# A change to a kernel

A Trainium2 kernel in Tile for eight cores. Each change is traced through the code before it is run; then its result is given, and at the end why.

## The inputs

From the reference program:

~~~python
D_MODEL = 1024
BATCH = 1
SEQ = 256
DEPTH = 1
MIX_WIDTH = D_MODEL
MOBA_WIDTH = MIX_WIDTH // 2
MOBA_HEAD_DIM = 64
MOBA_HEADS = MOBA_WIDTH // MOBA_HEAD_DIM
MOBA_BLOCK = 256
MOBA_TOPK = 3
QUERY_CHUNK = 128
GDN_WIDTH = MIX_WIDTH - MOBA_WIDTH
GDN_HEAD_DIM = 128
GDN_HEADS = GDN_WIDTH // GDN_HEAD_DIM
GDN_CONV = 4
GDN_CHUNK = 64
IN_SPLITS = (MOBA_WIDTH,) * 4 + (GDN_WIDTH,) * 4 + (GDN_HEADS, GDN_HEADS)
IN_WIDTH = sum(IN_SPLITS)
RMS_EPS = 1e-6
NEG_INF = -1e30
kernel_name = "hymba_moba_gated_deltanet_sandwich"
_drawn_inputs = setup_float32
def setup_float32(seed: int = 0) -> dict:
    key = jax.random.key(0)
    ks = jax.random.split(key, 9)
    f32 = jnp.float32
    x = jax.random.normal(ks[0], (BATCH, SEQ, D_MODEL), f32)
    norm_pre_w = 1.0 + 0.05 * jax.random.normal(ks[1], (DEPTH, D_MODEL), f32)
    w_in = jax.random.normal(ks[2], (DEPTH, D_MODEL, IN_WIDTH), f32) * D_MODEL ** -0.5
    conv_w = jax.random.normal(ks[3], (DEPTH, GDN_CONV, 3 * GDN_WIDTH), f32) * GDN_CONV ** -0.5
    a_log = jnp.log(jax.random.uniform(ks[4], (DEPTH, GDN_HEADS), f32, minval=1.0, maxval=16.0))
    dt = jnp.exp(jax.random.uniform(ks[5], (DEPTH, GDN_HEADS), f32,
                                    minval=math.log(1e-3), maxval=math.log(1e-1)))
    dt_bias = dt + jnp.log(-jnp.expm1(-dt))
    gdn_norm_w = 1.0 + 0.05 * jax.random.normal(ks[6], (DEPTH, GDN_HEAD_DIM), f32)
    w_out = jax.random.normal(ks[7], (DEPTH, MIX_WIDTH, D_MODEL), f32) * MIX_WIDTH ** -0.5
    norm_post_w = 1.0 + 0.05 * jax.random.normal(ks[8], (DEPTH, D_MODEL), f32)
    return {"x": x, "norm_pre_w": norm_pre_w, "w_in": w_in, "conv_w": conv_w,
            "a_log": a_log, "dt_bias": dt_bias, "gdn_norm_w": gdn_norm_w,
            "w_out": w_out, "norm_post_w": norm_post_w}
def setup_float32(seed=0):
    import zlib
    import numpy as np
    out = dict(_drawn_inputs(seed))
    spreads = {}
    factors = {}
    for name, (base, spread) in spreads.items():
        noise = np.random.default_rng([zlib.crc32(name.encode()), seed]).standard_normal(out[name].shape)
        drawn = base * np.exp(spread * noise) if base else spread * noise
        out[name] = __import__('jax').numpy.asarray(drawn.astype(out[name].dtype))
    for name, factor in factors.items():
        out[name] = (out[name] * factor).astype(out[name].dtype)
    return out
def setup_inputs():
    return {k: jnp.asarray(v).astype(jnp.bfloat16) for k, v in setup_float32(0).items()}
~~~

## The kernel

This version passes the check below.

~~~python
import ml_dtypes
from concourse import mybir
import concourse.bass as bass
from concourse.libnrt import get_dma_mask_from_physical, logical_to_physical_core_id
from concourse.replica_groups import CoreAddress
F32 = mybir.dt.float32
BF = mybir.dt.bfloat16
FP = mybir.dt.float16
ACT = mybir.ActivationFunctionType
ALU = mybir.AluOpType
AX = mybir.AxisListType
E = mybir.EngineType
SC = 0.125
EPS = 1e-6
EPSK = EPS * SC * SC
def input_shard_spec():
    return {}
def route(arm, r):
    lg = arm.logical - arm.logical % 8 + r
    ph = logical_to_physical_core_id(lg, arm.node_id_4)
    peer = CoreAddress.from_physical(ph)
    mask = get_dma_mask_from_physical(logical_to_physical_core_id(arm.logical, arm.node_id_4), ph)
    bits = [i for i in range(16) if mask >> i & 1][:8]
    assert len(bits) == 8
    return peer.pnc, peer.rid, sum(1 << i for i in bits)
def kernel(tc, ins, outs):
    nc = tc.nc
    V, S, G, T = nc.vector, nc.scalar, nc.gpsimd, nc.tensor
    x = ins["x"][0]
    w_in = ins["w_in"][0].rearrange("(p k) n -> p k n", k=8)
    w_out = ins["w_out"][0]
    out = outs[0][0]
    with tc.sbuf_pool(name="sb", bufs=1) as sb, tc.psum_pool(name="ps", bufs=8) as ps, tc.manual_schedule(engines={E.Activation, E.PE, E.DVE, E.Pool, E.SP}):
        cnt = [0]
        def st(shape, dtype, name):
            cnt[0] += 1
            return sb.tile(shape, dtype, name=f"{name}_{cnt[0]}")
        def pt(shape, dtype=F32):
            return ps.tile(shape, dtype, name="ps", tag="ps")
        S.preload_act_table_set("natural_log_exp_and_others")
        xt = [st([128, 1024], BF, "x") for _ in range(2)]
        wpre = st([128, 8], BF, "wpre")
        for b in range(2):
            nc.sync.dma_start(out=xt[b][:], in_=x[b * 128:(b + 1) * 128])
            if b == 0:
                nc.sync.dma_start(out=wpre[:], in_=ins["norm_pre_w"][0].rearrange("(p k) -> p k", k=8))
        cw = st([48, 128], BF, "cw")
        nc.sync.dma_start(out=cw[:], in_=ins["conv_w"][0].rearrange("t (s c) -> (t s) c", c=128))
        wab = st([128, 8, 8], BF, "wab")
        nc.sync.dma_start(out=wab[:], in_=w_in[:, :, 4096:4104])
        C = {}
        idf = C["idf"] = st([128, 128], F32, "idf")
        zb = C["zb"] = st([128, 512], BF, "zb")
        V.memset(zb[:], 0.0)
        G.memset(idf[:], 0.0)
        G.affine_select(out=idf[:], in_=idf[:], pattern=[[-1, 128]], compare_op=ALU.not_equal, fill=1.0, base=0, channel_multiplier=1)
        actA = st([128, 8, 32], BF, "actA")
        actB = st([128, 8, 32], BF, "actB")
        fin = st([128, 8, 256], BF, "fin")
        ob = st([128, 256], BF, "ob")
        XR = {"q": st([128, 256], FP, "xq"), "z": st([128, 256], BF, "xz")}
        with tc.collective(replica_groups=[list(range(8))], shared_outs=[actA[:], actB[:], fin[:], XR["q"][:], XR["z"][:]], sems=8) as cc:
            rA, rB, rX, rZ, *rF = cc.sems
            ad = st([128, 2, 4], BF, "ad")
            nc.gpsimd.dma_start(out=ad[:, 0], in_=ins["a_log"].broadcast_to([128, 4]))
            nc.gpsimd.dma_start(out=ad[:, 1], in_=ins["dt_bias"].broadcast_to([128, 4]))
            gnw = C["gnw"] = st([128, 1], BF, "gnw")
            nc.gpsimd.dma_start(out=gnw[:], in_=ins["gdn_norm_w"].rearrange("o p -> p o"))
            gnw32 = C["gnw32"] = st([128, 1], F32, "gnw32")
            onef = C["onef"] = st([128, 128], F32, "onef")
            V.memset(onef[:], 1.0)
            idb = C["idb"] = st([128, 128], BF, "idb")
            V.tensor_copy(out=idb[:], in_=idf[:])
            eps = C["eps"] = st([128, 1], F32, "eps")
            V.memset(eps[:], EPS)
            hlf = C["hlf"] = st([128, 2], F32, "hlf")
            V.memset(hlf[:], -0.5)
            onh = C["onh"] = st([128, 1], FP, "onh")
            V.memset(onh[:], 1.0)
            KAP = 128.0 * 128.0 * EPS
            khi = float(ml_dtypes.bfloat16(KAP))
            rn = C["rn"] = st([128, 2, 128], BF, "rn")
            V.memset(rn[:, 0], khi)
            V.memset(rn[:, 1], KAP - khi)
            oneb = C["oneb"] = st([128, 128], BF, "oneb")
            V.memset(oneb[:], 1.0)
            e5 = C["e5"] = st([128, 1], F32, "e5")
            V.memset(e5[:], 128.0 * EPS * EPSK)
            r32 = st([128, 32], F32, "r32")
            V.tensor_reduce(out=r32[:], in_=idf[:].rearrange("p (j t) -> p t j", j=4), axis=AX.X, op=ALU.add)
            m4 = st([128, 4, 32], F32, "m4")
            V.tensor_copy(out=m4[:], in_=r32[:].unsqueeze(1).to_broadcast([128, 4, 32]))
            sl8 = st([128, 8], F32, "sl8")
            for h in range(8):
                V.memset(sl8[:, h:h + 1], 8.0 * 2.0 ** -(h + 1))
            pw = pt([128, 512])
            for i in range(5):
                T.matmul(out=pw[:], lhsT=zb[:, 0:128], rhs=zb[:], start=True, stop=True)
            pxt = [pt([128, 4, 128], BF) for _ in range(4)]
            pc = pt([128, 48], BF)
            for b in range(2):
                for k in range(8):
                    T.transpose(out=pxt[2 * b + k // 4][:, k % 4], in_=xt[b][:].rearrange("t (p k) -> t k p", k=8)[:, k], identity=idb[:])
            T.transpose(out=pc[:], in_=cw[:], identity=idb[0:48, 0:48])
            pid = nc.partition_id()
            pid = nc.s_assert_within(nc.snap(pid), 0, 7)
            hd = nc.s_assert_within(nc.snap(pid & 3), 0, 3)
            off1 = nc.s_assert_within(nc.snap(2048 + pid * 128), 2048, 2944)
            off2 = nc.s_assert_within(nc.snap(512 + pid * 128 + (pid >> 2) * 2048), 512, 3456)
            W = {nm: st([128, 8, 128], BF, "w" + nm) for nm in "12gqvz"}
            nc.scalar.dma_start(out=W["1"][:], in_=w_in[:, :, bass.ds(off1, 128)])
            nc.sync.dma_start(out=W["2"][:], in_=w_in[:, :, bass.ds(off2, 128)])
            io = st([128, 256], F32, "io")
            G.iota(io[:], pattern=[[1, 256]], base=0, channel_multiplier=0, allow_small_or_imprecise_dtypes=True)
            wout = st([128, 8, 1024], BF, "wout")
            xr = st([128, 256], BF, "xr")
            wpost = st([128, 256], BF, "wpost")
            def load_wout(i):
                nc.sync.dma_start(out=wout[:, 2 * i:2 * i + 2], in_=w_out[256 * i:256 * (i + 1)].rearrange("(c p) n -> p c n", p=128))
            def load_rest():
                nc.sync.dma_start(out=xr[:], in_=x[bass.ds(pid * 32, 32)].rearrange("t (j f) -> j t f", j=4))
                nc.sync.dma_start(out=wpost[:], in_=ins["norm_post_w"][0].rearrange("(j f) -> j f", j=4).unsqueeze(1).to_broadcast([4, 32, 256]))
            sl = st([128, 2], F32, "sl")
            V.tensor_copy(out=sl[:], in_=sl8[:].rearrange("p (h j) -> p h j", j=2)[:, bass.ds(hd, 1)].rearrange("p o j -> p (o j)"))
            bias = C["bias"] = st([128, 2, 2, 256], BF, "bias")
            C["io"], C["sl"] = io, sl
            PN = {nm: st([128, 260], FP, "pn" + nm) for nm in "12gqvz"}
            for nm in "12":
                V.memset(PN[nm][:, 0:4], 0.0)
            idh = C["idh"] = st([128, 128], FP, "idh")
            V.tensor_copy(out=idh[:], in_=idf[:])
            nidh = C["nidh"] = st([128, 128], FP, "nidh")
            V.tensor_scalar(out=nidh[:], in0=idf[:], scalar1=-1.0, scalar2=None, op0=ALU.mult)
            xT = st([128, 8, 256], BF, "xT")
            ss = st([128, 2], F32, "ss")
            scr = st([128, 1024], BF, "scr")
            for b in range(2):
                S.activation(out=scr[:], in_=xt[b][:], func=ACT.Square, accum_out=ss[:, b:b + 1])
            cwT = C["cwT"] = st([128, 2, 4], F32, "cwT")
            for b in range(2):
                for h in range(2):
                    V.tensor_tensor(out=xT[:, 4 * h:4 * h + 4, b * 128:(b + 1) * 128], in0=pxt[2 * b + h][:], in1=wpre[:, 4 * h:4 * h + 4].unsqueeze(2).to_broadcast([128, 4, 128]), op=ALU.mult)
            for i, o in ((0, pid), (1, hd + 8)):
                V.tensor_scalar(out=cwT[:, i], in0=pc[:].rearrange("p (t a) -> p t a", a=12)[:, :, bass.ds(o, 1)].rearrange("p t o -> p (t o)"), scalar1=SC, scalar2=None, op0=ALU.mult)
            rstd = st([128, 2], F32, "rstd")
            rsh = st([128, 2, 2], BF, "rsh")
            lr = st([128, 2], F32, "lr")
            S.activation(out=lr[:], in_=ss[:], func=ACT.Ln, scale=1.0 / 1024, bias=eps[:])
            S.activation(out=rsh[:, 0], in_=lr[:], func=ACT.Exp, scale=-0.5)
            S.activation(out=rstd[:], in_=lr[:], func=ACT.Exp, scale=-0.5)
            G.tensor_tensor(out=rsh[:, 1], in0=rstd[:], in1=rsh[:, 0], op=ALU.subtract)
            u1 = C["u1"] = st([128, 4, 128], BF, "u1")
            G.memset(u1[:], 1.0)
            G.affine_select(out=u1[:, 0:2], in_=u1[:, 0:2], pattern=[[0, 2], [1, 128]], compare_op=ALU.is_ge, fill=0.0, base=0, channel_multiplier=-1)
            mU = C["mU"] = st([128, 128], BF, "mU")
            G.affine_select(out=mU[:], in_=zb[:, 0:128], pattern=[[1, 128]], compare_op=ALU.is_gt, fill=-1e30, base=0, channel_multiplier=-1)
            bc = st([128, 256], F32, "bc")
            dgs = C["dgs"] = st([128, 2, 4, 128], BF, "dgs")
            pr = {}
            def make_bc():
                pb = pt([128, 256])
                for w in range(2):
                    for b in range(2):
                        T.matmul(out=pb[:, b * 128:b * 128 + 128], lhsT=rsh[:, w, b:b + 1].to_broadcast([128, 128]), rhs=idb[:], start=(w == 0 and b == 0), stop=(w == 1 and b == 1))
                S.copy(out=bc[:], in_=pb[:])
            def diag_conv(eng, si):
                for t in range(4):
                    eng.tensor_scalar(out=dgs[:, si, t], in0=idb[:], scalar1=cwT[:, si, t:t + 1], scalar2=None, op0=ALU.mult)
            def proj(nm, ks=range(8), ts=slice(0, 256)):
                if nm not in pr:
                    pr[nm] = pt([128, 256])
                for k in ks:
                    T.matmul(out=pr[nm][:, ts], lhsT=W[nm][:, k], rhs=xT[:, k, ts], start=(k == 0), stop=(k == 7))
            def norm(nm):
                V.tensor_tensor(out=PN[nm][:, 4:260], in0=pr[nm][:], in1=bc[:], op=ALU.mult)
            def keep_warm(n=512):
                p = pt([128, 512])
                T.matmul(out=p[:, 0:n], lhsT=zb[:, 0:128], rhs=zb[:, 0:n], start=True, stop=True)
            C["keep_warm"] = keep_warm
            def gates_mm(p):
                for b in range(2):
                    for k in range(8):
                        T.matmul(out=p[:, b], lhsT=xT[:, k, b * 128:(b + 1) * 128], rhs=wab[:, k], start=(k == 0), stop=(k == 7))
            cv = C["cv"] = {}
            def conv(nm, si):
                p = cv[nm] = pt([128, 256])
                for t in range(4):
                    T.matmul(out=p[:], lhsT=dgs[:, si, t], rhs=PN[nm][:, 1 + t:257 + t], start=(t == 0), stop=(t == 3))
            def sigmoid(out, in_, scale):
                S.activation(out=out, in_=in_, func=ACT.Exp, scale=-scale)
                S.activation(out=out, in_=out, func=ACT.Ln, bias=1.0)
                S.activation(out=out, in_=out, func=ACT.Exp, scale=-1.0)
            actT = st([128, 256], BF, "actT")
            a2a = "R p (S t) -> S p R t"
            pid4 = pid < 4
            pms = []
            def out_proj(act, first):
                if first:
                    pms.append(pt([128, 256]))
                pm = pms[-1]
                for c in (range(0, 4) if first else range(4, 8)):
                    for j in range(4):
                        T.matmul(out=pm[32 * j:32 * j + 32], lhsT=act[:, c], rhs=wout[:, c, 256 * j:256 * j + 256], start=(c == 0), stop=(c == 7))
            def tail():
                cc.wait_inc(rB, 16, acquire=[actB[:]])
                out_proj(actB, False)
                pm = pms[-1]
                s2 = st([128, 1], F32, "s2")
                scr2 = st([128, 256], BF, "scr2")
                S.activation(out=scr2[:], in_=pm[:], func=ACT.Square, accum_out=s2[:])
                t1 = st([128, 256], F32, "t1")
                V.tensor_tensor(out=t1[:], in0=pm[:], in1=wpost[:], op=ALU.mult)
                p2 = pt([128, 1])
                T.matmul(out=p2[:], lhsT=m4[:].rearrange("p j t -> p (j t)"), rhs=s2[:], start=True, stop=True)
                r_ = st([128, 1], F32, "r_")
                S.activation(out=r_[:], in_=p2[:], func=ACT.Ln, scale=1.0 / 1024, bias=eps[:])
                S.activation(out=r_[:], in_=r_[:], func=ACT.Exp, scale=-0.5)
                parts = [(slice(32 * j, 32 * j + 32), rF[j]) for j in range(4)]
                V.scalar_tensor_tensor(out=ob[:], in0=t1[:], scalar=r_[:], in1=xr[:], op0=ALU.mult, op1=ALU.add)
                for hp, rr in parts:
                    inc = cc.remote_dma_broadcast_einops(fin[hp], ob[hp], remote_sem=rr, repeat="R p f -> S p R f")
                for hp, rr in parts:
                    cc.wait_inc(rr, inc, acquire=[fin[hp]])
                for j in range(4):
                    nc.sync.dma_start(out=out.rearrange("(r t) f -> t r f", r=8)[:, :, 256 * j:256 * j + 256], in_=fin[32 * j:32 * j + 32])
            def send_a(src):
                assert cc.remote_dma_broadcast_einops(actA[:], src, remote_sem=rA, rearrange=a2a) == 16
            def send_b(src):
                assert cc.remote_dma_broadcast_einops(actB[:], src, remote_sem=rB, rearrange=a2a) == 16
            def wait_a():
                cc.wait_inc(rA, 16, acquire=[actA[:]])
            def send_partner(xs, zs):
                for arm in tc.SwitchCoreId([E.Pool], n=128):
                    pnc, rid, mask = route(arm, (arm.logical % 8 + 4) % 8)
                    for dst, src, sem in ((XR["q"], xs, rX), (XR["z"], zs, rZ)):
                        cc.remote_dma(dst[:], src[:], remote_sem=sem, pid=pnc, routing_id=rid, dma_engine_mask=mask)
            def wait_partner():
                for nm, sem in (("q", rX), ("z", rZ)):
                    cc.wait_inc(sem, 8, acquire=[XR[nm][:]])
            C.update(send_a=send_a, send_b=send_b, wait_a=wait_a, send_partner=send_partner, wait_partner=wait_partner, out_proj=out_proj, wout=wout, actA=actA, load_wout=load_wout, load_rest=load_rest, w_in=w_in, W=W, hd=hd, pid=pid, XR=XR, nc=nc)
            with tc.If(pid4) as cmp:
                attention(nc, st, pt, C, proj, norm, make_bc, sigmoid, conv, diag_conv, PN, actT)
                tail()
            with cmp.Else():
                pr.clear()
                gdn(nc, st, pt, C, proj, norm, make_bc, sigmoid, conv, gates_mm, diag_conv, PN, actT, rstd, ad, hd)
                tail()
def attention(nc, st, pt, C, proj, norm, make_bc, sigmoid, conv, diag_conv, PN, actT):
    V, S, G, T = nc.vector, nc.scalar, nc.gpsimd, nc.tensor
    idb, idh, bias = C["idb"], C["idh"], C["bias"]
    W, w_in = C["W"], C["w_in"]
    for nm, off in (("q", 0), ("g", 3584), ("v", 1024), ("z", 1536)):
        nc.sync.dma_start(out=W[nm][:], in_=w_in[:, :, bass.ds(C["hd"] * 128 + off, 128)])
    C["load_rest"]()
    blk = [slice(0, 128), slice(128, 256)]
    units = [(h, b) for b in range(2) for h in range(2)]
    proj("1", ts=blk[0])
    make_bc()
    proj("1", ts=blk[1])
    diag_conv(V, 0)
    norm("1")
    for h, b in units:
        n = 128 * (b + 1)
        V.tensor_scalar(out=bias[:, h, b, 0:n], in0=C["io"][:, 0:n], scalar1=C["sl"][:, h:h + 1], scalar2=None, op0=ALU.mult)
        G.affine_select(out=bias[:, h, b, 0:n], in_=bias[:, h, b, 0:n], pattern=[[-1, n]], compare_op=ALU.is_ge, fill=-1e30, base=128 * b, channel_multiplier=1)
    V.tensor_copy(out=C["gnw32"][:], in_=C["gnw"][:])
    conv("1", 0)
    proj("2")
    norm("2")
    sq = st([128, 256], F32, "sq")
    xs = st([128, 256], FP, "xs")
    sigmoid(sq[:], C["cv"]["1"][:], 1.0 / SC)
    V.tensor_tensor(out=xs[:], in0=C["cv"]["1"][:], in1=sq[:], op=ALU.mult)
    ss = []
    for h, b in units:
        n = 128 * (b + 1)
        p = pt([128, 256])
        T.matmul(out=p[:, 0:n], lhsT=idb[:], rhs=bias[:, h, b, 0:n], start=True, stop=False)
        ss.append(p)
    proj("q")
    norm("q")
    V.memset(C["wout"][0:1, 0, 0:1], 0.0)
    for i in range(2):
        C["load_wout"](i)
    for i, (h, b) in enumerate(units):
        hp = slice(64 * h, 64 * h + 64)
        n = 128 * (b + 1)
        T.matmul(out=ss[i][:, 0:n], lhsT=PN["q"][hp, 4 + 128 * b:132 + 128 * b], rhs=PN["2"][hp, 4:4 + n], start=False, stop=True)
    proj("g")
    mx = st([128, 4], F32, "mx")
    nm = st([128, 4], F32, "nm")
    sm = st([128, 4], F32, "sm")
    rs = st([128, 4], F32, "rs")
    dg = st([128, 4, 128], BF, "dg")
    Pm = [st([128, 256], BF, "Pm") for _ in range(4)]
    def rowmax(i):
        V.tensor_reduce(out=mx[:, i:i + 1], in_=ss[i][:, 0:128 * (units[i][1] + 1)], axis=AX.X, op=ALU.max)
    def expo(i):
        n = 128 * (units[i][1] + 1)
        V.tensor_scalar(out=nm[:, i:i + 1], in0=mx[:, i:i + 1], scalar1=-0.125, scalar2=None, op0=ALU.mult)
        S.activation(out=Pm[i][:, 0:n], in_=ss[i][:, 0:n], func=ACT.Exp, scale=0.125, bias=nm[:, i:i + 1], accum_out=sm[:, i:i + 1])
    rowmax(0)
    rowmax(1)
    expo(0)
    rowmax(2)
    expo(1)
    rowmax(3)
    expo(2)
    norm("g")
    expo(3)
    thz = st([128, 256], F32, "thz")
    zs = st([128, 256], BF, "zs")
    sigmoid(thz[:], PN["g"][:, 4:260], 1.0)
    proj("v")
    for i in range(4):
        V.reciprocal(out=rs[:, i:i + 1], in_=sm[:, i:i + 1])
        if i == 1:
            norm("v")
        if i % 2:
            for j in (i - 1, i):
                V.tensor_scalar(out=dg[:, j], in0=idb[:], scalar1=rs[:, j:j + 1], scalar2=None, op0=ALU.mult)
    vn = st([128, 2, 128], FP, "vn")
    pv = pt([128, 2, 128], FP)
    proj("z")
    PT = [st([128, 2, 128], BF, "PT") for _ in range(4)]
    sz = st([128, 256], BF, "sz")
    tz = st([128, 256], F32, "tz")
    V.scalar_tensor_tensor(out=zs[:], in0=thz[:], scalar=C["gnw32"][:], in1=PN["g"][:, 4:260], op0=ALU.mult, op1=ALU.mult)
    V.memset(C["wout"][0:1, 4, 0:1], 0.0)
    for i in (2, 3):
        C["load_wout"](i)
    norm("z")
    C["send_partner"](xs, zs)
    C["send_b"](C["zb"][:, 0:256])
    for i, (h, b) in enumerate(units):
        pT = pt([128, 2, 128])
        for s in range(b + 1):
            T.matmul(out=pT[:, s], lhsT=Pm[i][:, 128 * s:128 * s + 128], rhs=dg[:, i], start=True, stop=True)
        if i == 1:
            for s in range(2):
                T.transpose(out=pv[:, s], in_=PN["v"][:, 4 + s * 128:4 + (s + 1) * 128], identity=idh[:])
            S.activation(out=tz[:], in_=PN["z"][:, 4:260], func=ACT.Exp, scale=-1.0)
        S.copy(out=PT[i][:, 0:b + 1], in_=pT[:, 0:b + 1])
    for _ in range(5):
        C["keep_warm"]()
    S.activation(out=tz[:], in_=tz[:], func=ACT.Ln, bias=1.0)
    S.copy(out=vn[:], in_=pv[:])
    S.activation(out=tz[:], in_=tz[:], func=ACT.Exp, scale=-1.0)
    V.tensor_tensor(out=sz[:], in0=tz[:], in1=PN["z"][:, 4:260], op=ALU.mult)
    for b in range(2):
        o = pt([128, 128])
        for h in range(2):
            hp = slice(64 * h, 64 * h + 64)
            for s in range(b + 1):
                T.matmul(out=o[hp, :], lhsT=vn[:, s, hp], rhs=PT[2 * b + h][:, s], start=(s == 0), stop=(s == b))
        V.tensor_tensor(out=actT[:, 128 * b:128 * b + 128], in0=o[:], in1=sz[:, 128 * b:128 * b + 128], op=ALU.mult)
    C["send_a"](actT[:])
    for _ in range(6):
        C["keep_warm"]()
    C["wait_a"]()
    C["out_proj"](C["actA"], True)
    for _ in range(2):
        C["keep_warm"](256)
def gdn(nc, st, pt, C, proj, norm, make_bc, sigmoid, conv, gates_mm, diag_conv, PN, actT, rstd, ad, hd):
    V, S, G, T = nc.vector, nc.scalar, nc.gpsimd, nc.tensor
    idb, idh, nidh, u1, hlf, onh, zb, rn, oneb, e5 = (C[k] for k in ("idb", "idh", "nidh", "u1", "hlf", "onh", "zb", "rn", "oneb", "e5"))
    keep_warm, cv, XR = C["keep_warm"], C["cv"], C["XR"]
    blk = [slice(0, 128), slice(128, 256)]
    for i in range(4):
        C["load_wout"](i)
    C["load_rest"]()
    nea = st([128, 4], F32, "nea")
    S.activation(out=nea[:], in_=ad[:, 0], func=ACT.Exp)
    proj("1", ts=blk[0])
    make_bc()
    proj("1", ts=blk[1])
    pa = pt([128, 2, 8])
    gates_mm(pa)
    dgs, cwT = C["dgs"], C["cwT"]
    dth = st([128, 1], F32, "dth")
    V.tensor_copy(out=dth[:], in_=ad[:, 1, bass.ds(hd, 1)])
    nnea = st([128, 1], F32, "nnea")
    V.tensor_scalar(out=nnea[:], in0=nea[:, bass.ds(hd, 1)], scalar1=-1.0, scalar2=None, op0=ALU.mult)
    def diag(eng, si, t):
        eng.tensor_scalar(out=dgs[:, si, t], in0=idb[:], scalar1=cwT[:, si, t:t + 1], scalar2=None, op0=ALU.mult)
    for t in range(3):
        diag(V, 0, t)
    norm("1")
    y4 = st([128, 2, 2], F32, "y4")
    V.tensor_tensor(out=y4[:], in0=pa[:].rearrange("p b (a h) -> p a b h", a=2)[:, :, :, bass.ds(hd, 1)].rearrange("p a b o -> p a (b o)"), in1=rstd[:].unsqueeze(1).to_broadcast([128, 2, 2]), op=ALU.mult)
    diag(V, 0, 3)
    diag_conv(G, 1)
    C["send_a"](zb[:, 0:256])
    ay = st([128, 2], F32, "ay")
    beta = st([128, 2], F32, "beta")
    S.activation(out=ay[:], in_=y4[:, 1], func=ACT.Abs, bias=dth[:])
    S.activation(out=beta[:], in_=y4[:, 0], func=ACT.Exp, scale=-1.0)
    S.activation(out=ay[:], in_=ay[:], func=ACT.Exp, scale=-1.0)
    conv("1", 0)
    sk = st([128, 256], F32, "sk")
    S.activation(out=sk[:, blk[0]], in_=cv["1"][:, blk[0]], func=ACT.Exp, scale=-1.0 / SC)
    S.activation(out=ay[:], in_=ay[:], func=ACT.Ln, bias=1.0)
    S.activation(out=sk[:, blk[1]], in_=cv["1"][:, blk[1]], func=ACT.Exp, scale=-1.0 / SC)
    for kw in (dict(func=ACT.Ln, bias=1.0), dict(func=ACT.Exp, scale=-1.0)):
        for b in range(2):
            S.activation(out=sk[:, blk[b]], in_=sk[:, blk[b]], **kw)
    y = st([128, 2], F32, "y")
    V.tensor_scalar(out=y[:], in0=y4[:, 1], scalar1=dth[:], scalar2=0.0, op0=ALU.add, op1=ALU.max)
    V.tensor_scalar(out=y[:], in0=y[:], scalar1=nnea[:], scalar2=None, op0=ALU.mult)
    g = st([128, 2], F32, "g")
    gs = st([128, 2, 2], BF, "gs")
    V.tensor_scalar(out=beta[:], in0=beta[:], scalar1=1.0, scalar2=None, op0=ALU.add)
    V.scalar_tensor_tensor(out=g[:], in0=ay[:], scalar=nnea[:], in1=y[:], op0=ALU.mult, op1=ALU.add)
    V.scalar_tensor_tensor(out=gs[:, 0], in0=ay[:], scalar=nnea[:], in1=y[:], op0=ALU.mult, op1=ALU.add)
    V.reciprocal(out=beta[:], in_=beta[:])
    V.tensor_tensor(out=gs[:, 1], in0=g[:], in1=gs[:, 0], op=ALU.subtract)
    proj("2")
    norm("2")
    pg = pt([128, 2])
    pb = [pt([128, 128]) for _ in range(2)]
    kx = pt([128, 2, 128])
    for b in range(2):
        T.matmul(out=pb[b][:], lhsT=idb[:], rhs=C["mU"][:], start=True, stop=False)
    def gbc(out, w, b, cols, start, stop):
        T.matmul(out=out, lhsT=gs[:, w, b:b + 1].to_broadcast([128, 128]), rhs=u1[:, cols], start=start, stop=stop)
    for w in range(2):
        T.matmul(out=pg[:], lhsT=u1[:, 0], rhs=gs[:, w], start=(w == 0), stop=False)
        T.matmul(out=pg[:, 1:2], lhsT=u1[:, 2], rhs=gs[:, w, 0:1], start=False, stop=(w == 1))
        gbc(pb[0][:], w, 0, 0, False, w == 1)
        gbc(pb[1][:], w, 0, 2, False, False)
        gbc(pb[1][:], w, 1, 0, False, w == 1)
    nGc = st([128, 2], F32, "nGc")
    V.tensor_scalar(out=nGc[:], in0=pg[:], scalar1=-1.0, scalar2=None, op0=ALU.mult)
    DS = st([128, 3, 128], F32, "DS")
    for b in range(2):
        S.activation(out=DS[:, 2 * b], in_=pb[b][:], func=ACT.Exp, bias=nGc[:, b:b + 1])
    K = st([128, 256], FP, "Xk")
    k2 = st([128, 256], FP, "k2")
    for b in range(2):
        V.tensor_tensor(out=K[:, blk[b]], in0=cv["1"][:, blk[b]], in1=sk[:, blk[b]], op=ALU.mult)
    for b in range(2):
        V.tensor_tensor(out=k2[:, blk[b]], in0=K[:, blk[b]], in1=K[:, blk[b]], op=ALU.mult)
    kk = [pt([128, 128]) for _ in range(2)]
    for b in range(2):
        T.matmul(out=kk[b][:], lhsT=K[:, blk[b]], rhs=K[:, blk[b]], start=True, stop=True)
    cv["2"] = pt([128, 256])
    def conv_v(ts):
        for t in ts:
            T.matmul(out=cv["2"][:], lhsT=dgs[:, 1, t], rhs=PN["2"][:, 1 + t:257 + t], start=(t == 0), stop=(t == 3))
    conv_v((0, 1))
    psk = pt([128, 2])
    for b in range(2):
        T.matmul(out=psk[:, b:b + 1], lhsT=k2[:, blk[b]], rhs=onh[:], start=True, stop=True)
    T.matmul(out=kx[:, 0], lhsT=K[:, blk[0]], rhs=K[:, blk[1]], start=True, stop=True)
    Qm = [st([128, 128], FP, "Qm") for _ in range(2)]
    Pm = [st([128, 128], FP, "Pm") for _ in range(2)]
    sse = st([128, 2], F32, "sse")
    rc = st([128, 2], F32, "rc")
    c = st([128, 2], F32, "c")
    V.tensor_tensor(out=Qm[0][:], in0=kk[0][:], in1=DS[:, 0], op=ALU.mult)
    V.tensor_tensor(out=Qm[1][:], in0=kk[1][:], in1=DS[:, 2], op=ALU.mult)
    V.tensor_scalar(out=sse[:], in0=psk[:], scalar1=EPSK, scalar2=None, op0=ALU.add)
    V.reciprocal(out=rc[:], in_=sse[:])
    ptq = [pt([128, 128], FP) for _ in range(2)]
    for b in range(2):
        T.transpose(out=ptq[b][:], in_=Qm[b][:], identity=idh[:])
    conv_v((2, 3))
    for w in range(2):
        gbc(kx[:, 1], w, 0, 2, w == 0, False)
        gbc(kx[:, 1], w, 1, 0, False, w == 1)
    for b in range(2):
        V.tensor_scalar(out=Pm[b][:], in0=ptq[b][:], scalar1=rc[:, b:b + 1], scalar2=beta[:, b:b + 1], op0=ALU.mult, op1=ALU.mult)
    V.tensor_tensor(out=c[:], in0=beta[:], in1=rc[:], op=ALU.mult)
    nc1 = st([128, 1], F32, "nc1")
    V.tensor_scalar(out=nc1[:], in0=c[:, 1:2], scalar1=-1.0, scalar2=None, op0=ALU.mult)
    sv = st([128, 256], F32, "sv")
    S.activation(out=sv[:], in_=cv["2"][:], func=ACT.Exp, scale=-1.0 / SC)
    S.activation(out=sv[:], in_=sv[:], func=ACT.Ln, bias=1.0)
    XT = [st([128, 128], FP, "XT") for _ in range(2)]
    for b in range(2):
        G.tensor_copy(out=XT[b][:], in_=idh[:])
    Qx = st([128, 128], FP, "Qx")
    rho = st([128, 2], F32, "rho")
    G.tensor_tensor(out=rho[:], in0=sse[:], in1=hlf[:], op=ALU.pow)
    br = st([128, 2], F32, "br")
    G.tensor_tensor(out=br[:], in0=rho[:], in1=beta[:], op=ALU.mult)
    G.tensor_scalar(out=br[:], in0=br[:], scalar1=1.0 / SC, scalar2=None, op0=ALU.mult)
    for b in range(2):
        G.tensor_tensor(out=DS[:, 2 * b], in0=DS[:, 2 * b], in1=C["idf"][:], op=ALU.add)
    r = st([128, 2, 128], FP, "r")
    SQ = st([128, 3, 128], FP, "SQ")
    q2 = st([128, 256], BF, "q2")
    Q, sz = XR["q"], XR["z"]
    Xv = st([128, 256], FP, "Xv")
    nN = st([128, 128], FP, "nN")
    def update_x(it, P, dve=False):
        n = 128 - (1 << it)
        for b in range(2):
            px = pt([128, 128])
            T.matmul(out=px[0:n], lhsT=idh[:, 0:n], rhs=XT[b][:] if it else idh[:], start=True, stop=False)
            T.matmul(out=px[0:n], lhsT=P[b][:, 0:n], rhs=XT[b][:] if it else nidh[:], start=False, stop=True)
            if b and dve:
                V.tensor_copy(out=XT[b][0:n], in_=px[0:n])
            else:
                S.copy(out=XT[b][0:n], in_=px[0:n])
    Po = None
    for it in range(6):
        n = 128 - (1 << it)
        m = 128 - (2 << it)
        Pn = [st([128, 128], FP, "Pm") for _ in range(2)]
        Qn = [st([128, 128], FP, "Qm") for _ in range(2)]
        for b in range(2):
            if it < 5 or b == 1:
                pp = pt([128, 128])
                T.matmul(out=pp[:, 0:m], lhsT=Qm[b][0:n, :], rhs=Pm[b][0:n, 0:m], start=True, stop=True)
                V.tensor_scalar(out=Pn[b][:, 0:m], in0=pp[:, 0:m], scalar1=c[:, b:b + 1], scalar2=None, op0=ALU.mult)
            if it < 5 or b == 0:
                pq = pt([128, 128])
                lo = 0 if it < 5 else 64
                T.matmul(out=pq[0:m, lo:], lhsT=Pm[b][0:n, 0:m], rhs=Qm[b][0:n, lo:], start=True, stop=True)
                S.copy(out=Qn[b][0:m, lo:], in_=pq[0:m, lo:])
        if it == 0:
            S.activation(out=sv[:], in_=sv[:], func=ACT.Exp, scale=-1.0)
        if it == 2:
            S.activation(out=DS[:, 1], in_=kx[:, 1], func=ACT.Exp, bias=nGc[:, 0:1])
        if it:
            update_x(it - 1, Po, it == 2)
        if it == 1:
            V.tensor_tensor(out=Xv[:], in0=cv["2"][:], in1=sv[:], op=ALU.mult)
        if it == 2:
            pv = pt([128, 2, 128], FP)
            for b in range(2):
                T.transpose(out=pv[:, b], in_=Xv[:, blk[b]], identity=idh[:])
        if it == 3:
            V.tensor_tensor(out=r[:], in0=pv[:], in1=br[:].unsqueeze(2).to_broadcast([128, 2, 128]), op=ALU.mult)
            C["wait_partner"]()
            sq = pt([128, 3, 128])
            T.matmul(out=sq[:, 0:2].rearrange("p a t -> p (a t)"), lhsT=K[:, blk[0]], rhs=Q[:], start=True, stop=True)
            T.matmul(out=sq[:, 2], lhsT=K[:, blk[1]], rhs=Q[:, blk[1]], start=True, stop=True)
            G.tensor_tensor(out=q2[:], in0=Q[:], in1=Q[:], op=ALU.mult)
        if it == 4:
            V.tensor_tensor(out=Qx[:], in0=kx[:, 0], in1=DS[:, 1], op=ALU.mult)
        Po, Pm, Qm = Pm, Pn, Qn
    pr0 = pt([128, 128])
    T.matmul(out=pr0[64:128], lhsT=Qm[0][0:64, 64:128], rhs=r[0:64, 0], start=True, stop=True)
    pn = pt([128, 128], FP)
    T.transpose(out=pn[:], in_=Qx[:], identity=idh[:])
    update_x(5, Po)
    S.activation(out=nN[:], in_=pn[:], func=ACT.Copy, scale=nc1[:])
    V.scalar_tensor_tensor(out=r[64:128, 0], in0=pr0[64:128], scalar=c[64:128, 0:1], in1=r[64:128, 0], op0=ALU.mult, op1=ALU.add)
    pz = pt([128, 128])
    T.matmul(out=pz[:], lhsT=XT[1][:], rhs=r[:, 1], start=True, stop=False)
    pz0 = pt([128, 128])
    T.matmul(out=pz0[:], lhsT=XT[0][:], rhs=r[:, 0], start=True, stop=True)
    pe = pt([128, 128])
    T.matmul(out=pe[:], lhsT=nN[:], rhs=XT[1][:], start=True, stop=True)
    z0 = st([128, 128], FP, "z0")
    z1 = st([128, 128], FP, "z1")
    Et = st([128, 128], FP, "Et")
    V.tensor_tensor(out=SQ[:, 2], in0=sq[:, 2], in1=DS[:, 2], op=ALU.mult)
    V.tensor_copy(out=z0[:], in_=pz0[:])
    S.copy(out=Et[:], in_=pe[:])
    ps1 = pt([128, 128])
    T.matmul(out=ps1[0:64], lhsT=Pm[1][:, 0:64], rhs=SQ[:, 2], start=True, stop=True)
    for i in (0, 1):
        V.tensor_tensor(out=SQ[:, i], in0=sq[:, i], in1=DS[:, i], op=ALU.mult)
    V.tensor_tensor(out=SQ[0:64, 2], in0=ps1[0:64], in1=SQ[0:64, 2], op=ALU.add)
    o2 = [st([128, 128], BF, "o2") for _ in range(2)]
    tt = [st([128, 128], F32, "tt") for _ in range(2)]
    rb = [st([128, 128], F32, "rb") for _ in range(2)]
    po = [pt([128, 128]) for _ in range(2)]
    prr = [pt([128, 128]) for _ in range(2)]
    for b in range(2):
        for w in range(2):
            T.matmul(out=prr[b][:], lhsT=rn[:, w], rhs=q2[:, blk[b]], start=(w == 0), stop=False)
    T.matmul(out=pz[:], lhsT=Et[:], rhs=z0[:], start=False, stop=True)
    T.matmul(out=po[0][:], lhsT=z0[:], rhs=SQ[:, 0], start=True, stop=True)
    T.matmul(out=po[1][:], lhsT=z0[:], rhs=SQ[:, 1], start=True, stop=False)
    V.tensor_copy(out=z1[:], in_=pz[:])
    S.activation(out=o2[0][:], in_=po[0][:], func=ACT.Square)
    keep_warm(256)
    T.matmul(out=po[1][:], lhsT=z1[:], rhs=SQ[:, 2], start=False, stop=True)
    T.matmul(out=prr[0][:], lhsT=oneb[:], rhs=o2[0][:], start=False, stop=True)
    V.tensor_tensor(out=tt[0][:], in0=po[0][:], in1=sz[:, blk[0]], op=ALU.mult)
    S.activation(out=o2[1][:], in_=po[1][:], func=ACT.Square)
    S.activation(out=rb[0][:], in_=prr[0][:], func=ACT.Ln, scale=1.0 / 128, bias=e5[:])
    T.matmul(out=prr[1][:], lhsT=oneb[:], rhs=o2[1][:], start=False, stop=True)
    V.tensor_tensor(out=tt[1][:], in0=po[1][:], in1=sz[:, blk[1]], op=ALU.mult)
    S.activation(out=rb[1][:], in_=prr[1][:], func=ACT.Ln, scale=1.0 / 128, bias=e5[:])
    for b in range(2):
        S.activation(out=rb[b][:], in_=rb[b][:], func=ACT.Exp, scale=-0.5)
        V.tensor_tensor(out=actT[:, blk[b]], in0=tt[b][:], in1=rb[b][:], op=ALU.mult)
    C["send_b"](actT[:])
    C["wait_a"]()
    C["out_proj"](C["actA"], True)
    for _ in range(2):
        keep_warm(512)
~~~

## The check

Each version is built for the chip and then run in the instruction-level simulator with its race detector on. The run must end, and the outputs must be finite and agree with the reference within bounds. A version can fail by a data race, a semaphore race, a deadlock, NaN or inf, wrong values, a read of memory that it has not written, or a refusal by the build. The simulator fills memory that was never written with NaN and refuses most reads of bytes that still belong to an earlier tile. Tile gives a tile its slot at its first write; tiles of one tag take their slots in the order in which the code first writes them, while other ready work may be reordered; a deadlock over slots is found when the kernel is built.

## Change 1, to the kernel above

~~~diff
--- before.py
+++ after.py
@@ -237,7 +237,7 @@
             def wait_partner():
                 for nm, sem in (("q", rX), ("z", rZ)):
                     cc.wait_inc(sem, 8, acquire=[XR[nm][:]])
-            C.update(send_a=send_a, send_b=send_b, wait_a=wait_a, send_partner=send_partner, wait_partner=wait_partner, out_proj=out_proj, wout=wout, actA=actA, load_wout=load_wout, load_rest=load_rest, w_in=w_in, W=W, hd=hd, pid=pid, XR=XR, nc=nc)
+            C.update(send_a=send_a, send_b=send_b, wait_a=wait_a, send_partner=send_partner, wait_partner=wait_partner, out_proj=out_proj, wout=wout, actA=actA, load_wout=load_wout, load_rest=load_rest, w_in=w_in, W=W, hd=hd, pid=pid, XR=XR, nc=nc, pr=pr, bc=bc)
             with tc.If(pid4) as cmp:
                 attention(nc, st, pt, C, proj, norm, make_bc, sigmoid, conv, diag_conv, PN, actT)
                 tail()
@@ -264,6 +264,7 @@
         V.tensor_scalar(out=bias[:, h, b, 0:n], in0=C["io"][:, 0:n], scalar1=C["sl"][:, h:h + 1], scalar2=None, op0=ALU.mult)
         G.affine_select(out=bias[:, h, b, 0:n], in_=bias[:, h, b, 0:n], pattern=[[-1, n]], compare_op=ALU.is_ge, fill=-1e30, base=128 * b, channel_multiplier=1)
     V.tensor_copy(out=C["gnw32"][:], in_=C["gnw"][:])
+    C["send_b"](C["zb"][:, 0:256])
     conv("1", 0)
     proj("2")
     norm("2")
@@ -331,7 +332,6 @@
         C["load_wout"](i)
     norm("z")
     C["send_partner"](xs, zs)
-    C["send_b"](C["zb"][:, 0:256])
     for i, (h, b) in enumerate(units):
         pT = pt([128, 2, 128])
         for s in range(b + 1):
@@ -378,59 +378,66 @@
     gates_mm(pa)
     dgs, cwT = C["dgs"], C["cwT"]
     dth = st([128, 1], F32, "dth")
-    V.tensor_copy(out=dth[:], in_=ad[:, 1, bass.ds(hd, 1)])
     nnea = st([128, 1], F32, "nnea")
-    V.tensor_scalar(out=nnea[:], in0=nea[:, bass.ds(hd, 1)], scalar1=-1.0, scalar2=None, op0=ALU.mult)
     def diag(eng, si, t):
         eng.tensor_scalar(out=dgs[:, si, t], in0=idb[:], scalar1=cwT[:, si, t:t + 1], scalar2=None, op0=ALU.mult)
-    for t in range(3):
+    for t in range(2):
         diag(V, 0, t)
+    V.tensor_copy(out=dth[:], in_=ad[:, 1, bass.ds(hd, 1)])
+    V.tensor_scalar(out=nnea[:], in0=nea[:, bass.ds(hd, 1)], scalar1=-1.0, scalar2=None, op0=ALU.mult)
+    for t in (2, 3):
+        S.activation(out=dgs[:, 0, t], in_=idb[:], func=ACT.Copy, scale=cwT[:, 0, t:t + 1])
     norm("1")
     y4 = st([128, 2, 2], F32, "y4")
     V.tensor_tensor(out=y4[:], in0=pa[:].rearrange("p b (a h) -> p a b h", a=2)[:, :, :, bass.ds(hd, 1)].rearrange("p a b o -> p a (b o)"), in1=rstd[:].unsqueeze(1).to_broadcast([128, 2, 2]), op=ALU.mult)
-    diag(V, 0, 3)
-    diag_conv(G, 1)
+    for t in range(3):
+        diag(G, 1, t)
     C["send_a"](zb[:, 0:256])
     ay = st([128, 2], F32, "ay")
     beta = st([128, 2], F32, "beta")
     S.activation(out=ay[:], in_=y4[:, 1], func=ACT.Abs, bias=dth[:])
-    S.activation(out=beta[:], in_=y4[:, 0], func=ACT.Exp, scale=-1.0)
     S.activation(out=ay[:], in_=ay[:], func=ACT.Exp, scale=-1.0)
+    S.activation(out=ay[:], in_=ay[:], func=ACT.Ln, bias=1.0)
     conv("1", 0)
     sk = st([128, 256], F32, "sk")
     S.activation(out=sk[:, blk[0]], in_=cv["1"][:, blk[0]], func=ACT.Exp, scale=-1.0 / SC)
-    S.activation(out=ay[:], in_=ay[:], func=ACT.Ln, bias=1.0)
+    S.activation(out=beta[:], in_=y4[:, 0], func=ACT.Exp, scale=-1.0)
     S.activation(out=sk[:, blk[1]], in_=cv["1"][:, blk[1]], func=ACT.Exp, scale=-1.0 / SC)
     for kw in (dict(func=ACT.Ln, bias=1.0), dict(func=ACT.Exp, scale=-1.0)):
         for b in range(2):
             S.activation(out=sk[:, blk[b]], in_=sk[:, blk[b]], **kw)
     y = st([128, 2], F32, "y")
     V.tensor_scalar(out=y[:], in0=y4[:, 1], scalar1=dth[:], scalar2=0.0, op0=ALU.add, op1=ALU.max)
+    diag(V, 1, 3)
     V.tensor_scalar(out=y[:], in0=y[:], scalar1=nnea[:], scalar2=None, op0=ALU.mult)
     g = st([128, 2], F32, "g")
     gs = st([128, 2, 2], BF, "gs")
-    V.tensor_scalar(out=beta[:], in0=beta[:], scalar1=1.0, scalar2=None, op0=ALU.add)
     V.scalar_tensor_tensor(out=g[:], in0=ay[:], scalar=nnea[:], in1=y[:], op0=ALU.mult, op1=ALU.add)
     V.scalar_tensor_tensor(out=gs[:, 0], in0=ay[:], scalar=nnea[:], in1=y[:], op0=ALU.mult, op1=ALU.add)
-    V.reciprocal(out=beta[:], in_=beta[:])
     V.tensor_tensor(out=gs[:, 1], in0=g[:], in1=gs[:, 0], op=ALU.subtract)
-    proj("2")
-    norm("2")
     pg = pt([128, 2])
     pb = [pt([128, 128]) for _ in range(2)]
     kx = pt([128, 2, 128])
-    for b in range(2):
-        T.matmul(out=pb[b][:], lhsT=idb[:], rhs=C["mU"][:], start=True, stop=False)
     def gbc(out, w, b, cols, start, stop):
         T.matmul(out=out, lhsT=gs[:, w, b:b + 1].to_broadcast([128, 128]), rhs=u1[:, cols], start=start, stop=stop)
+    proj("2", ts=blk[0])
+    V.tensor_tensor(out=PN["2"][:, 4:132], in0=C["pr"]["2"][:, blk[0]], in1=C["bc"][:, blk[0]], op=ALU.mult)
+    V.tensor_scalar(out=beta[:], in0=beta[:], scalar1=1.0, scalar2=None, op0=ALU.add)
+    for b in range(2):
+        T.matmul(out=pb[b][:], lhsT=idb[:], rhs=C["mU"][:], start=True, stop=False)
     for w in range(2):
         T.matmul(out=pg[:], lhsT=u1[:, 0], rhs=gs[:, w], start=(w == 0), stop=False)
         T.matmul(out=pg[:, 1:2], lhsT=u1[:, 2], rhs=gs[:, w, 0:1], start=False, stop=(w == 1))
+    proj("2", ts=blk[1])
+    for w in range(2):
         gbc(pb[0][:], w, 0, 0, False, w == 1)
+    for w in range(2):
         gbc(pb[1][:], w, 0, 2, False, False)
         gbc(pb[1][:], w, 1, 0, False, w == 1)
     nGc = st([128, 2], F32, "nGc")
     V.tensor_scalar(out=nGc[:], in0=pg[:], scalar1=-1.0, scalar2=None, op0=ALU.mult)
+    V.reciprocal(out=beta[:], in_=beta[:])
+    V.tensor_tensor(out=PN["2"][:, 132:260], in0=C["pr"]["2"][:, blk[1]], in1=C["bc"][:, blk[1]], op=ALU.mult)
     DS = st([128, 3, 128], F32, "DS")
     for b in range(2):
         S.activation(out=DS[:, 2 * b], in_=pb[b][:], func=ACT.Exp, bias=nGc[:, b:b + 1])
@@ -438,20 +445,17 @@
     k2 = st([128, 256], FP, "k2")
     for b in range(2):
         V.tensor_tensor(out=K[:, blk[b]], in0=cv["1"][:, blk[b]], in1=sk[:, blk[b]], op=ALU.mult)
-    for b in range(2):
-        V.tensor_tensor(out=k2[:, blk[b]], in0=K[:, blk[b]], in1=K[:, blk[b]], op=ALU.mult)
+        G.tensor_tensor(out=k2[:, blk[b]], in0=K[:, blk[b]], in1=K[:, blk[b]], op=ALU.mult)
     kk = [pt([128, 128]) for _ in range(2)]
-    for b in range(2):
-        T.matmul(out=kk[b][:], lhsT=K[:, blk[b]], rhs=K[:, blk[b]], start=True, stop=True)
     cv["2"] = pt([128, 256])
     def conv_v(ts):
         for t in ts:
             T.matmul(out=cv["2"][:], lhsT=dgs[:, 1, t], rhs=PN["2"][:, 1 + t:257 + t], start=(t == 0), stop=(t == 3))
-    conv_v((0, 1))
+    T.matmul(out=kk[0][:], lhsT=K[:, blk[0]], rhs=K[:, blk[0]], start=True, stop=True)
+    conv_v((0,))
+    T.matmul(out=kk[1][:], lhsT=K[:, blk[1]], rhs=K[:, blk[1]], start=True, stop=True)
+    conv_v((1, 2, 3))
     psk = pt([128, 2])
-    for b in range(2):
-        T.matmul(out=psk[:, b:b + 1], lhsT=k2[:, blk[b]], rhs=onh[:], start=True, stop=True)
-    T.matmul(out=kx[:, 0], lhsT=K[:, blk[0]], rhs=K[:, blk[1]], start=True, stop=True)
     Qm = [st([128, 128], FP, "Qm") for _ in range(2)]
     Pm = [st([128, 128], FP, "Pm") for _ in range(2)]
     sse = st([128, 2], F32, "sse")
@@ -459,23 +463,27 @@
     c = st([128, 2], F32, "c")
     V.tensor_tensor(out=Qm[0][:], in0=kk[0][:], in1=DS[:, 0], op=ALU.mult)
     V.tensor_tensor(out=Qm[1][:], in0=kk[1][:], in1=DS[:, 2], op=ALU.mult)
+    ptq = [pt([128, 128], FP) for _ in range(2)]
+    T.transpose(out=ptq[0][:], in_=Qm[0][:], identity=idh[:])
+    for b in range(2):
+        T.matmul(out=psk[:, b:b + 1], lhsT=k2[:, blk[b]], rhs=onh[:], start=True, stop=True)
+    T.transpose(out=ptq[1][:], in_=Qm[1][:], identity=idh[:])
     V.tensor_scalar(out=sse[:], in0=psk[:], scalar1=EPSK, scalar2=None, op0=ALU.add)
     V.reciprocal(out=rc[:], in_=sse[:])
-    ptq = [pt([128, 128], FP) for _ in range(2)]
-    for b in range(2):
-        T.transpose(out=ptq[b][:], in_=Qm[b][:], identity=idh[:])
-    conv_v((2, 3))
+    T.matmul(out=kx[:, 0], lhsT=K[:, blk[0]], rhs=K[:, blk[1]], start=True, stop=True)
     for w in range(2):
         gbc(kx[:, 1], w, 0, 2, w == 0, False)
         gbc(kx[:, 1], w, 1, 0, False, w == 1)
     for b in range(2):
         V.tensor_scalar(out=Pm[b][:], in0=ptq[b][:], scalar1=rc[:, b:b + 1], scalar2=beta[:, b:b + 1], op0=ALU.mult, op1=ALU.mult)
     V.tensor_tensor(out=c[:], in0=beta[:], in1=rc[:], op=ALU.mult)
-    nc1 = st([128, 1], F32, "nc1")
-    V.tensor_scalar(out=nc1[:], in0=c[:, 1:2], scalar1=-1.0, scalar2=None, op0=ALU.mult)
     sv = st([128, 256], F32, "sv")
+    Xv = st([128, 256], FP, "Xv")
     S.activation(out=sv[:], in_=cv["2"][:], func=ACT.Exp, scale=-1.0 / SC)
     S.activation(out=sv[:], in_=sv[:], func=ACT.Ln, bias=1.0)
+    S.activation(out=sv[:], in_=sv[:], func=ACT.Exp, scale=-1.0)
+    S.activation(out=DS[:, 1], in_=kx[:, 1], func=ACT.Exp, bias=nGc[:, 0:1])
+    V.tensor_tensor(out=Xv[:, blk[0]], in0=cv["2"][:, blk[0]], in1=sv[:, blk[0]], op=ALU.mult)
     XT = [st([128, 128], FP, "XT") for _ in range(2)]
     for b in range(2):
         G.tensor_copy(out=XT[b][:], in_=idh[:])
@@ -485,13 +493,14 @@
     br = st([128, 2], F32, "br")
     G.tensor_tensor(out=br[:], in0=rho[:], in1=beta[:], op=ALU.mult)
     G.tensor_scalar(out=br[:], in0=br[:], scalar1=1.0 / SC, scalar2=None, op0=ALU.mult)
+    nc1 = st([128, 1], F32, "nc1")
+    G.tensor_scalar(out=nc1[:], in0=c[:, 1:2], scalar1=-1.0, scalar2=None, op0=ALU.mult)
     for b in range(2):
         G.tensor_tensor(out=DS[:, 2 * b], in0=DS[:, 2 * b], in1=C["idf"][:], op=ALU.add)
     r = st([128, 2, 128], FP, "r")
     SQ = st([128, 3, 128], FP, "SQ")
     q2 = st([128, 256], BF, "q2")
     Q, sz = XR["q"], XR["z"]
-    Xv = st([128, 256], FP, "Xv")
     nN = st([128, 128], FP, "nN")
     def update_x(it, P, dve=False):
         n = 128 - (1 << it)
@@ -519,41 +528,40 @@
                 lo = 0 if it < 5 else 64
                 T.matmul(out=pq[0:m, lo:], lhsT=Pm[b][0:n, 0:m], rhs=Qm[b][0:n, lo:], start=True, stop=True)
                 S.copy(out=Qn[b][0:m, lo:], in_=pq[0:m, lo:])
+        if it < 5:
+            update_x(it, Pm, it >= 3)
         if it == 0:
-            S.activation(out=sv[:], in_=sv[:], func=ACT.Exp, scale=-1.0)
-        if it == 2:
-            S.activation(out=DS[:, 1], in_=kx[:, 1], func=ACT.Exp, bias=nGc[:, 0:1])
-        if it:
-            update_x(it - 1, Po, it == 2)
+            V.tensor_tensor(out=Xv[:, blk[1]], in0=cv["2"][:, blk[1]], in1=sv[:, blk[1]], op=ALU.mult)
         if it == 1:
-            V.tensor_tensor(out=Xv[:], in0=cv["2"][:], in1=sv[:], op=ALU.mult)
-        if it == 2:
             pv = pt([128, 2, 128], FP)
             for b in range(2):
                 T.transpose(out=pv[:, b], in_=Xv[:, blk[b]], identity=idh[:])
+        if it in (1, 2):
+            b = it - 1
+            S.activation(out=r[:, b], in_=pv[:, b], func=ACT.Copy, scale=br[:, b:b + 1])
+        if it == 2:
+            V.tensor_tensor(out=Qx[:], in0=kx[:, 0], in1=DS[:, 1], op=ALU.mult)
+            pn = pt([128, 128], FP)
         if it == 3:
-            V.tensor_tensor(out=r[:], in0=pv[:], in1=br[:].unsqueeze(2).to_broadcast([128, 2, 128]), op=ALU.mult)
+            T.transpose(out=pn[:], in_=Qx[:], identity=idh[:])
             C["wait_partner"]()
-            sq = pt([128, 3, 128])
-            T.matmul(out=sq[:, 0:2].rearrange("p a t -> p (a t)"), lhsT=K[:, blk[0]], rhs=Q[:], start=True, stop=True)
-            T.matmul(out=sq[:, 2], lhsT=K[:, blk[1]], rhs=Q[:, blk[1]], start=True, stop=True)
+        if it == 4:
+            V.tensor_scalar(out=nN[:], in0=pn[:], scalar1=nc1[:], scalar2=None, op0=ALU.mult)
             G.tensor_tensor(out=q2[:], in0=Q[:], in1=Q[:], op=ALU.mult)
-        if it == 4:
-            V.tensor_tensor(out=Qx[:], in0=kx[:, 0], in1=DS[:, 1], op=ALU.mult)
         Po, Pm, Qm = Pm, Pn, Qn
     pr0 = pt([128, 128])
     T.matmul(out=pr0[64:128], lhsT=Qm[0][0:64, 64:128], rhs=r[0:64, 0], start=True, stop=True)
-    pn = pt([128, 128], FP)
-    T.transpose(out=pn[:], in_=Qx[:], identity=idh[:])
-    update_x(5, Po)
-    S.activation(out=nN[:], in_=pn[:], func=ACT.Copy, scale=nc1[:])
+    update_x(5, Po, True)
+    sq = pt([128, 3, 128])
+    T.matmul(out=sq[:, 2], lhsT=K[:, blk[1]], rhs=Q[:, blk[1]], start=True, stop=True)
     V.scalar_tensor_tensor(out=r[64:128, 0], in0=pr0[64:128], scalar=c[64:128, 0:1], in1=r[64:128, 0], op0=ALU.mult, op1=ALU.add)
-    pz = pt([128, 128])
-    T.matmul(out=pz[:], lhsT=XT[1][:], rhs=r[:, 1], start=True, stop=False)
     pz0 = pt([128, 128])
     T.matmul(out=pz0[:], lhsT=XT[0][:], rhs=r[:, 0], start=True, stop=True)
     pe = pt([128, 128])
     T.matmul(out=pe[:], lhsT=nN[:], rhs=XT[1][:], start=True, stop=True)
+    pz = pt([128, 128])
+    T.matmul(out=pz[:], lhsT=XT[1][:], rhs=r[:, 1], start=True, stop=False)
+    T.matmul(out=sq[:, 0:2].rearrange("p a t -> p (a t)"), lhsT=K[:, blk[0]], rhs=Q[:], start=True, stop=True)
     z0 = st([128, 128], FP, "z0")
     z1 = st([128, 128], FP, "z1")
     Et = st([128, 128], FP, "Et")
@@ -590,8 +598,9 @@
     for b in range(2):
         S.activation(out=rb[b][:], in_=rb[b][:], func=ACT.Exp, scale=-0.5)
         V.tensor_tensor(out=actT[:, blk[b]], in0=tt[b][:], in1=rb[b][:], op=ALU.mult)
+    for _ in range(2):
+        keep_warm(512)
     C["send_b"](actT[:])
     C["wait_a"]()
     C["out_proj"](C["actA"], True)
-    for _ in range(2):
-        keep_warm(512)
+    keep_warm(384)
~~~

### Trace

1. The diff in order.
- `C.update` gains `pr=pr, bc=bc`.
- Attention: `C["send_b"](C["zb"][:, 0:256])` moves from after `send_partner` to before `conv("1", 0)` (semaphore rB, buffer actB).
- gdn gates: `dth`/`nnea` move below two diags; taps 2 and 3 of `dgs[:, 0]` go to ScalarE; taps of `dgs[:, 1]` are split between GpSimd and VectorE; `beta` and `ay` steps move.
- `proj("2")` is halved, with VectorE reads of bank pr2 by half; mask and gate matmuls are reordered (pb, pg).
- `k2` goes to GpSimd; kk, cv2, psk, ptq and kx are reordered; `sv`, `DS[:, 1]` and `Xv` move up; `nc1` goes to GpSimd.
- Loop: `update_x(it, Pm, ...)` replaces `update_x(it - 1, Po, ...)`; `r` goes to ScalarE; Qx, pn and nN move; `sq` leaves the loop.
- Tail of gdn: pz is written after pe, and keep_warm moves before `send_b`.

2. New names. `pr = {}` and `bc = st(...)` both precede `C.update`. The Else branch does `pr.clear()` on the same dict, then `proj("2", ts=blk[0])` inserts key "2" before `C["pr"]["2"]` is read. `bc` is written by `make_bc()` in this branch.

3. Early `send_b` in attention. Could rB be met by the wrong increments? Each core still calls it once: attention cores with zeros, gdn cores with actT. The only wait is `cc.wait_inc(rB, 16, ...)` in `tail`. rA, rX and rZ are separate semaphores. Could actB be overwritten while in use? Its only local reader is `out_proj(actB, False)` after that wait, and no local instruction but the send itself writes it. The source zb was memset before the collective and is only read afterwards. Four senders merely arrive earlier.

4. Gate operands. `S.activation(out=dgs[:, 0, t], in_=idb[:], func=ACT.Copy, scale=cwT[:, 0, t:t + 1])` has SBUF operands and a [128,1] fp32 scale; the Trainium skill lists a per-partition pointer as a legal scale. Taps 0 and 1 come from VectorE, 2 and 3 from ScalarE, all before `conv("1", 0)`. In row 1, GpSimd writes taps 0, 1, 2 and VectorE writes 3 before conv_v. dth is written before the Abs and nnea before `y`. beta runs Exp, +1, reciprocal, in that order, before Pm and c use it. ay runs Abs, Exp, Ln before g.

5. Halved proj. `start=(k == 0)` on columns 128-255 clears the bits of the whole bank; does it lose columns 0-127? The skill's PSUM page says bits are cleared, not data, and the first half is already complete. Can VectorE's read of columns 0-127 collide with PE writing 128-255 in the same bank? Tile's bank-level tracking orders two engines on one bank inside one tensor, so the second half waits for the read. Does that wait form a cycle? VectorE's order is gs, PN2 first half, beta+1, nGc, reciprocal, PN2 second half. PE's order is proj first half, mask, pg, proj second half, gbc. The first read needs only the first half; nGc needs pg, which needs gs. Every edge points forward.

6. PN["2"] coverage: columns 0-3 memset earlier, 4-131 and 132-259 from the two halves. conv_v tap 3 reads columns 4-259, tap 0 reads 1-256. All are written.

7. Accumulation groups. pb[0]: mask start, then w=0 and w=1 with stop. pb[1]: mask, then two terms per w. pg: w=0 starts both columns, column 1 gets its extra term, w=1 ends it. conv_v((0,)) then (1, 2, 3), with kk[1] between in another bank. kx: the product at `kx[:, 0]` completes, then gbc at `kx[:, 1]` starts; the clear leaves the first half's data. sq writes third 2 first, then thirds 0-1 with a start; again only bits are lost.

8. PSUM slots, eight for the tag. Do tiles with later readers ever exceed eight? After conv 1: cv1, pr2, pb0, pb1, pg = 5. After K: kk0, cv2, kk1 = 3; Qm frees both kk. Then ptq0, psk, ptq1 and kx join cv2, 5 at most. Trip 0: cv2, kx plus at most one short-lived tile; cv2 ends at Xv's second half. Trip 1: kx and pv. Trip 2: kx and pv end. Trip 3: pn, ending at trip 4. After the loop: pr0 with px and sq, then sq, pz0, pe, pz = 4. Later pz, po0, po1, prr0, prr1 and a keep_warm tile = 6. Every release precedes in code the write that could need its slot, so no slot cycle appears.

9. update_x indexing. Before, trip i used level i-1 with Po, which was that level's Pm. Now trip 0 uses level 0 with Pm (n = 127), trip 3 level 3 (n = 120), trip 4 level 4 (n = 112); after the loop Po is trip 5's Pm and level 5 has n = 96. Pm columns for level 5 were written at trip 4 with m = 128 - 32 = 96, matching. Trip 5 skips because `it < 5`. Level 0 reads idh/nidh; row 127 of XT remains from GpSimd's copy, which precedes update_x(0).

10. Early loop data. Xv's first half follows the final Exp of sv; its second half is at trip 0; transposes come at trip 1. `r[:, 0]` at trip 1 and `r[:, 1]` at trip 2 read pv and br, which GpSimd forms before the loop. Both precede pr0. ScalarE reading fp16 from PSUM is allowed.

11. Qx at trip 2 reads kx[:, 0] and DS[:, 1], both done before the loop. pn is transposed at trip 3, nN is on VectorE at trip 4 with nc1 from GpSimd, pe later. GpSimd's `DS[:, 2 * b]` addition still follows both Qm products in code, so the mask is unspoiled there and the identity is present for SQ. k2, nc1 and q2 touch SBUF only, as GpSimd requires; psk's matmuls follow k2.

12. Partner data. The wait at trip 3 precedes q2 at trip 4, sq after the loop and the sz products, with `acquire=[XR[nm][:]]`. Attention's send_partner waits on nothing that its partner does in `gdn`, so no cross-core cycle arises; gdn's send_a is before that wait.

13. Tail: keep_warm before `send_b` only occupies PE with released tiles; pm is allocated afterwards and lives through `tail` beside at most p2 and a warm tile.

14. Weighing. Nothing found fails. The riskiest new access is the VectorE read of half of pr2 between two PE groups in its bank, closed by bank-level ordering and by the clear affecting bits only. Next is the shifted update_x, closed by the matching 96 columns. The forecast is a pass.

Verdict before the run: it passes the check (chance of passing: 88 in 100).

### Result

The version passed the check.

## Why change 1 passed

A near version read memory that it had not written, or went out of bounds:

~~~text
concourse.bass_interp.WorkerFailure: Worker process crashed during simulation: 5 (exit code 1), 6 (exit code 1), 7 (exit code 1), 8 (exit code 1)
Worker 5 raised RuntimeError: Attempt to read data for psum tensor ps_1059 (id: 53) accessed memory that's potentially conflicting with
- ps_1006 (line 39, id: 49)
(The other workers' errors are in this exception's `raised`, and on stderr.)
~~~

From that version to this one:

~~~diff
--- before.py
+++ after.py
@@ -464,11 +464,11 @@
     V.tensor_tensor(out=Qm[0][:], in0=kk[0][:], in1=DS[:, 0], op=ALU.mult)
     V.tensor_tensor(out=Qm[1][:], in0=kk[1][:], in1=DS[:, 2], op=ALU.mult)
+    ptq = [pt([128, 128], FP) for _ in range(2)]
+    T.transpose(out=ptq[0][:], in_=Qm[0][:], identity=idh[:])
+    for b in range(2):
+        T.matmul(out=psk[:, b:b + 1], lhsT=k2[:, blk[b]], rhs=onh[:], start=True, stop=True)
+    T.transpose(out=ptq[1][:], in_=Qm[1][:], identity=idh[:])
     V.tensor_scalar(out=sse[:], in0=psk[:], scalar1=EPSK, scalar2=None, op0=ALU.add)
     V.reciprocal(out=rc[:], in_=sse[:])
-    ptq = [pt([128, 128], FP) for _ in range(2)]
-    T.transpose(out=ptq[0][:], in_=Qm[0][:], identity=idh[:])
-    for b in range(2):
-        T.matmul(out=psk[:, b:b + 1], lhsT=k2[:, blk[b]], rhs=onh[:], start=True, stop=True)
-    T.transpose(out=ptq[1][:], in_=Qm[1][:], identity=idh[:])
     T.matmul(out=kx[:, 0], lhsT=K[:, blk[0]], rhs=K[:, blk[1]], start=True, stop=True)
     for w in range(2):
~~~

The place most easily broken is the order around `psk`. Change 1 takes its two matmuls away from the allocation `psk = pt([128, 2])` and puts them between the two `ptq` transposes. What keeps it right is that `T.matmul(out=psk[:, b:b + 1], ...)` for both b still stands before `V.tensor_scalar(out=sse[:], in0=psk[:], ...)`, so both columns are written when `sse` is formed.

The near version had that read, and `V.reciprocal(out=rc[:], in_=sse[:])`, ahead of the `psk` matmuls. Dependencies follow written order and a tile gets its slot at its first write, so the read met a tile nothing had written, in bytes of an earlier tile. The message reports a read of `ps_1059` conflicting with `ps_1006`; `ps_1059` is `psk`, the only PSUM tile that the near version reads before its first write. The print does not say how the ids are numbered; if they count the `pt` calls from 1, id 53 is `psk` and id 49, `ps_1006`, is `pr["2"]`. The printed difference only moves this group, and four workers failed, fitting the four cores that take `gdn`.

The deciding rule, slot at first write plus refusal of an earlier tile's bytes, is the stated rule of the check, and the message shows it. The kernel before the change was protected by the same order, matmuls before `sse`.

The trace in hindsight. The nearest to the deciding point are step 8, which counts `psk` among five live tiles, and step 11, which orders `psk`'s matmuls after `k2`. Neither quotes the reader `in0=psk[:]` and sets it after both matmuls, so the one order the near version broke goes unstated. Two recounts hold: at most five tiles at `ptq` and 96 columns at level 5. The six near the end is five in the order of the code, because `V.tensor_copy(out=z1[:], in_=pz[:])`, the last read of `pz`, stands before `keep_warm(256)`; both numbers are below eight. The pass settles, for the simulator, the slot question of step 8 and the halved bank of step 5; timing on a chip is not run.

To carry over. When a change moves the matmuls that first write a PSUM tile away from its allocation, find the tile's first reader and check that every such matmul that writes columns it reads still stands before it in the code, and do the same for the later readers.
